# A change to a kernel

A Trainium2 kernel in raw Bass. Each change is traced through the code before it is run; then its result is given, and at the end why.

## The inputs

From the reference program:

~~~python
D_MODEL = 2048
BATCH = 1
SEQ = 256
DEPTH = 1
DEC_BATCH = 8
DEC_SEQ = 4
PAST_LEN = 256
PAGE_SIZE = 128
GDN_HEADS = 8
GDN_DK = 128
GDN_DV = 128
GDN_CONV = 4
GDN_CHUNK = 64
GDN_QK_W = GDN_HEADS * GDN_DK
GDN_V_W = GDN_HEADS * GDN_DV
DSA_HEADS = 8
DSA_KV_HEADS = 2
DSA_HEAD_DIM = 128
IDX_HEADS = 8
IDX_DIM = 64
IDX_SCALE = IDX_HEADS ** -0.5 * IDX_DIM ** -0.5
DSA_TOPK = 256
Q_BLOCK = 128
ROPE_THETA = 500000.0
ROPE_FRACTION = 4
D_FF = 5632
FFN_CONV = 3
NORM_EPS = 1e-6
kernel_name = "hybrid_gdn_dsa_convffn_decode_step"
~~~

The reference program's inputs, by name, type and shape:

~~~text
x_prompt: float32 [1, 256, 2048]
x_sample: float32 [8, 4, 2048]
c_prompt: float32 [1, 2048]
c_sample: float32 [8, 2048]
cache_k: float32 [1, 20, 128, 2, 128]
cache_v: float32 [1, 20, 128, 2, 128]
cache_idx_k: float32 [1, 20, 128, 64]
page_table: int32 [8, 2]
state_gdn: float32 [1, 8, 8, 128, 128]
state_gdn_conv: float32 [1, 8, 3, 3072]
state_ffn_conv: float32 [1, 8, 2, 11264]
w_ada: float32 [1, 2048, 12288]
b_ada: float32 [1, 12288]
g_norm1: float32 [1, 2048]
w_in: float32 [1, 2048, 10328]
w_gdn_conv: float32 [1, 4, 3072]
a_log: float32 [1, 8]
dt_bias: float32 [1, 8]
g_gdn_norm: float32 [1, 128]
w_gdn_out: float32 [1, 1024, 2048]
w_dsa_out: float32 [1, 1024, 2048]
w_o: float32 [1, 2048, 2048]
g_norm2: float32 [1, 2048]
w_up: float32 [1, 2048, 11264]
w_ffn_conv: float32 [1, 3, 11264]
b_ffn_conv: float32 [1, 11264]
w_down: float32 [1, 5632, 2048]
g_final: float32 [2048]
~~~

## The kernel

This version passes the check below. Parts that the changes do not touch are left out, as marked.

~~~python
from contextlib import ExitStack
import numpy as np
import concourse.bass as bass
from concourse import mybir
P = 128
D_MODEL, SEQ, DB, TS = 2048, 256, 8, 4
PAGE, PAST, NPOOL = 128, 256, 20
H, DK, CONV = 8, 128, 4
QH, KV, HD = 8, 2, 128
IH, ID = 8, 64
D_FF, FCONV = 5632, 3
ROPE_THETA, EPS = 500000.0, 1e-6
# ... lines 13 to 23 stand in the diff
NCH = FT // FC
LV = 7
L_S = PAST + TS
# ... lines 27 to 31 left out
V_BADA = 0
V_G1 = V_BADA + 6 * KT
V_G2 = V_G1 + KT
V_GF = V_G2 + KT
V_WC = V_GF + KT
V_WF = V_WC + CONV * QKV_T
# ... lines 38 to 55 stand in the diff
    c = {}
    c["ident"] = np.eye(P, dtype=f)
    c["ones"] = np.ones((P, P), f)
# ... lines 59 to 107 left out
def decoder_step(nc, A, O):
    f32, f32r, i32 = mybir.dt.float32, mybir.dt.float32r, mybir.dt.int32
    ALU, ACT, AX = mybir.AluOpType, mybir.ActivationFunctionType, mybir.AxisListType
    ds = bass.ds
    ctx = ExitStack()
    with ctx:
        base0 = ((nc.sbuf_base + 31) // 32) * 32
        class Place:
            def __init__(self, at):
                self.at = at
            def take(self, name, shape, dt=f32):
                size = 4 * int(np.prod(shape[1:]))
                t = nc.alloc_sbuf_tensor_at(name, shape, dt, offset=self.at)
                self.at += (size + 31) // 32 * 32
                return t
        fixed = Place(base0)
# ... lines 124 to 126 left out
        for name, size in CONST_SIZE.items():
            cv[name] = consts[:, off:off + size]
            off += size
        ident, ones = cv["ident"], cv["ones"]
# ... lines 131 to 135 left out
        causal = cv["causal"].rearrange("p (c k) -> p c k", c=2)
# ... lines 137 to 152 stand in the diff
        og_p = Place(rest_at)
# ... lines 154 to 156 left out
        qkv = pl.take("qkv", [P, QKV_T, N])
        z = pl.take("z", [P, Z_T, N])
        dsa_at = pl.at
# ... lines 160 to 165 stand in the diff
        cst = ip.take("cst", [P, QKV_T, HI_S + NS])
        cpt = ip.take("cpt", [P, QKV_T, CONV - 1])
# ... lines 168 to 173 left out
        np_ = Place(qkv_at)
        sq = np_.take("sq", [P, 2, N])
# ... lines 176 to 181 stand in the diff
        sqb = gp.take("sqb", [P, 2, N])
        nrm = gp.take("nrm", [P, 2, N])
        qk = gp.take("qk", [P, 2, N])
        rows_m = gp.take("rows_m", [H, 3, N])
        br = gp.take("br", [P, 3, N])
        e_p = gp.take("e_p", [P, 2, P])
# ... lines 188 to 202 stand in the diff
        r_s = gq.take("r_s", [NS, P])
        u_p = gq.take("u_p", [P, P])
# ... lines 205 to 215 left out
        dp = Place(ring_at)
        v_c = dp.take("v_c", [P, DB, PAST // PAGE, KV * HD])
        dq_ = Place(qkv_at)
        do_hi = dq_.take("do_hi", [P, QH, N], f32r)
# ... lines 220 to 227 stand in the diff
        wk_s = dr.take("wk_s", [NS, L_S])
        iw_t = dr.take("iw_t", [P, 2, IH])
# ... lines 230 to 232 left out
        assert dr.at <= rest_at, (dr.at, rest_at)
        dt_ = Place(tail_at)
# ... lines 235 to 242 stand in the diff
        q_m = dt2.take("q_m", [P, DB, NS])
# ... lines 244 to 273 left out
        bank = [ctx.enter_context(nc.psum_tensor(f"bank{i}", [P, 512], f32)) for i in range(8)]
        def sem(name):
# ... lines 276 to 282 stand in the diff
        const_in, x_in, x_back, out_done = sem("const_in"), sem("x_in"), sem("x_back"), sem("out_done")
        c_ready = sem("c_ready")
        sq_ready, sq_used, ssq_ready, rs_ready = sem("sq_ready"), sem("sq_used"), sem("ssq_ready"), sem("rs_ready")
        h_t, h_hi_ready, h_lo_ready = sem("h_t"), sem("h_hi_ready"), sem("h_lo_ready")
        conv_y, conv_used = sem("conv_y"), sem("conv_used")
        small_done = sem("small_done")
        row_dve, row_act, row_tr, row_end = sem("row_dve"), sem("row_act"), sem("row_tr"), sem("row_end")
        G = {n: sem("gdn_" + n) for n in (
            "sq ssq rowm bc nrm br qk gram kt e d t1 t1t x xs dt t kss ra rt rs u us kend qkd sa S1 ks rb sb o osq "
            "oss on sin spout ssout dve act").split()}
        X = {n: sem("dsa_" + n) for n in (
            "load rot rotd vt vtd iqm idx rel acc newk topk q rotq s m p pn pt ptm pts o on ot end outd ikn").split()}
        g_sig, mix_done = sem("g_sig"), sem("mix_done")
        x_done = sem("x_done")
        sil_done, act_ready, down_done = sem("sil_done"), sem("act_ready"), sem("down_done")
        y_ready = sem("y_ready")
        used = [0] * 4
        gbase = {}
        for name, groups, sets in (("ada1", 2 * KT // CT, 2), ("qkv", QKV_T // CT, 2), ("z", Z_T // CT, 2),
# ... lines 302 to 304 left out
            gbase[name] = list(used)
            for s_ in range(sets):
# ... lines 307 to 331 stand in the diff
            sp.wait_ge(G["spout"], 16 * H)
            sp.wait_ge(G["ssout"], 16 * H)
        @block.gpsimd
        def _(pool):
            for r in range(RAW):
                pool.sem_inc(raw_free[r], 1)
            pool.sem_inc(ring_free, RING)
# ... lines 339 to 351 stand in the diff
                        pool.wait_ge(h_hi_ready, i * 2 + base + s_ + 1)
                        k = i * 2 + s_
                        nc.gpsimd.tensor_tensor(h_lo[:, ds(k, 1), :].rearrange("p k n -> p (k n)"), hf[:, s_, :],
                                                h_hi[:, ds(k, 1), :].rearrange("p k n -> p (k n)").bitcast(f32),
                                                ALU.subtract).then_inc(h_lo_ready, 1)
            def run(name, first, count, per):
# ... lines 358 to 370 stand in the diff
            act.sem_inc(conv_used, 2)
# ... lines 372 to 378 stand in the diff
            act.dma_start(ptab[:, :], A["ptab"]).then_inc(X["load"], 16)
            def hi(name, j, i=0, per=0):
# ... lines 381 to 393 stand in the diff
                act.wait_ge(ssq_ready, n + 1)
                A_(rsb[:, :], bank[7][:, 0:N], ACT.Ln, bias=eps_c, scale=1.0 / D_MODEL)
                act.drain()
                A_(rsb[:, :], rsb[:, :], ACT.Exp, scale=-0.5).then_inc(rs_ready, 1)
            def h_round(base):
                with act.Fori(0, KT // 2) as i:
                    for s_ in range(2):
                        act.wait_ge(h_t, i * 2 + base + s_ + 1)
                        A_(h_hi[:, ds(i * 2 + s_, 1), :].rearrange("p k n -> p (k n)"), hf[:, s_, :],
                           ACT.Copy).then_inc(h_hi_ready, 1)
# ... lines 404 to 407 left out
            act.dma_start(cst[:, :, 0:HI_S], A["gdn_hist"].rearrange("p (t n) -> p t n", t=QKV_T)).then_inc(const_in, 16)
            LA = 2
# ... lines 410 to 462 left out
            act.dma_start(O["gdn_tail_s"].rearrange("p (t n) -> p t n", t=QKV_T), cst[:, :, HI_S + NS - HI_S:]).then_inc(out_done, 16)
            act.dma_start(O["gdn_tail_p"], cpt[:, :, :].rearrange("p t n -> p (t n)")).then_inc(out_done, 16)
            def g_load(h):
                act.dma_start(st_in[:, :, :].rearrange("p b n -> p (b n)"),
                              A["state"][ds(h, 1), :, :].rearrange("h p n -> (h p) n")).then_inc(G["sin"], 16)
            g_load(0)
            act.wait_ge(out_done, 32)
# ... lines 470 to 475 stand in the diff
                act.drain()
                A_(nrm[:, :, :], nrm[:, :, :], ACT.Exp, scale=-0.5).then_inc(G["nrm"], 1)
                act.wait_ge(G["bc"], h + 1)
                for m in range(3):
                    last = A_(br[:, m, :], bank[4 + m][:, 0:N], ACT.Copy)
                last.then_inc(G["br"], 1)
# ... lines 482 to 484 left out
                for l in range(1, LV):
                    act.wait_ge(G["x"], h * (LV - 1) + l)
# ... lines 487 to 492 stand in the diff
                        A_(r_s[:, :], bank[6][0:NS, P:2 * P], ACT.Copy)
                    A_(r_p[:, :], bank[6][:, 0:P], ACT.Copy).then_inc(G["rs"], 1)
                    act.wait_ge(G["u"], h * 2 + c + 1)
# ... lines 496 to 501 stand in the diff
                              st_out[:, :, :].rearrange("p b n -> p (b n)")).then_inc(G["ssout"], 16)
# ... lines 503 to 511 left out
            with ExitStack() as rs_:
                act.wait_ge(X["load"], 16)
                for b in range(DB):
                    for g in range(PAST // PAGE):
                        pid = act.value_load(ptab[0:1, 2 * b + g:2 * b + g + 1], min_val=0, max_val=NPOOL - 1)
                        act.dma_start(kt_c[:, b, :, PAGE * g:PAGE * (g + 1)],
                                      A["ck"][ds(pid, 1), :, :].rearrange("s p (k n) -> (s p) k n", k=KV)).then_inc(X["load"], 16)
# ... lines 519 to 523 left out
            act.dma_start(O["k"], dsa[:, QH:QH + KV, :].rearrange("p k n -> p (k n)")).then_inc(out_done, 16)
            act.dma_start(O["v"], dsa[:, QH + KV:QH + 2 * KV, :].rearrange("p k n -> p (k n)")).then_inc(out_done, 16)
# ... lines 526 to 531 left out
            A_(iw_s[:, :], bank[6][0:NS, 2 * IH:3 * IH], ACT.Copy, scale=IDX_SCALE).then_inc(X["vtd"], 1)
            for n in range(3 * IH):
# ... lines 534 to 538 left out
                else:
                    A_(rel[0:NS, n % 2, :], bank[2 + n % 2][0:NS, 0:L_S], ACT.Relu).then_inc(X["rel"], 1)
# ... lines 541 to 553 stand in the diff
                act.wait_ge(mix_done, i * 2 + g0 + 1)
                for c in range(CT):
                    last = A_(sg[:, which, c, :], bank[2 * bs + c][:, 0:N], ACT.Sigmoid)
                last.then_inc(g_sig, 1)
# ... lines 558 to 560 left out
            act.wait_ge(X["end"], QH)
# ... lines 562 to 575 left out
            bs, cnt = grp("out", 4, 4 * (KT // CT) - 1)
# ... lines 577 to 587 left out
            def ffn_silu(c0, q0, i):
                for c in range(CT):
                    t = i * FC + c0 + c
                    act.wait_ge(conv_y, QKV_T + i * FC + c0 + c + 1)
                    A_(fsil[:, c, :], fy[:, c, :], ACT.Silu,
                       bias=vec[:, ds(t + V_BF, 1)]).then_inc(sil_done, 1)
# ... lines 594 to 603 left out
            with act.Fori(0, NCH - 1) as i:
# ... lines 605 to 607 left out
                for j in range(4, 20):
                    hi("ffn", 16 + LA + j, i, 24)
# ... lines 610 to 616 stand in the diff
            act.dma_start(O["ffn_tail_p"], fpt[:, :, :].rearrange("p t n -> p (t n)")).then_inc(out_done, 16)
            norm_stats(2)
        @block.vector
        def _(dve):
            V = nc.vector
            T_, S_, STT, CP = V.tensor_tensor, V.tensor_scalar, V.scalar_tensor_tensor, V.tensor_copy
# ... lines 623 to 635 stand in the diff
# ... lines 636 to 736 left out
            def ada2(n, it):
                bs, cnt = grp("ada2", 1, n, it, 2)
                dve.wait_ge(grp_ready[bs], cnt + 1)
                cond(0, 2 * KT + (it * 2 + n) * CT).then_inc(grp_free[bs], 1)
            with dve.Fori(0, H) as h:
# ... lines 742 to 799 left out
# ... lines 800 to 806 stand in the diff
                    tv = tt[:, 0:w_, :].rearrange("p c n -> p (c n)")
                    T_(tv, tv, bank[5][:, 0:w_ * P], ALU.subtract)
# ... lines 809 to 825 left out
# ... lines 826 to 838 stand in the diff
                T_(o_b[:, :], o_b[:, :], row(z[:, ds(h, 1), :]), ALU.mult)
# ... lines 840 to 868 left out
            for n in range(3 * IH):
                dve.wait_ge(X["rel"], n + 1)
                h_ = n % IH
                if n < 2 * IH:
                    out_, in_, w_ = sc_p[:, n // IH, :], rel[:, n % 2, 0:SEQ], iw_t[:, n // IH, h_:h_ + 1]
# ... lines 874 to 913 left out
            with dve.Fori(0, QH) as h:
# ... lines 915 to 932 left out
                S_(stat[:, 0, 0:2], stat[:, 2, 0:2], -(HD ** -0.5), None, ALU.mult)
# ... lines 934 to 940 stand in the diff
# ... lines 941 to 951 left out
                for c in range(2):
                    S_(o_n[:, c, :], bank[7][:, c * P:(c + 1) * P], stat[:, 3, c:c + 1], None, ALU.mult)
# ... lines 954 to 965 stand in the diff
                for g0 in range(2):
                    for which in range(2):
                        bs, cnt = grp("out", 4, 4 * g0 + 2 + which, i, 8)
                        dve.wait_ge(g_sig, (i * 2 + g0) * 2 + which + 1)
                        dve.wait_ge(grp_ready[bs], cnt + 1)
# ... lines 971 to 993 left out
            with dve.Fori(0, 2) as i:
                for g in range(4):
                    bs, cnt = grp("wo", 4, g, i, 4)
# ... lines 997 to 1034 left out
            def ffn_down(g, idx, per):
                for m in range(KT // CT):
                    bs, cnt = grp("ffn", 4, g + m, idx, per)
# ... lines 1038 to 1055 left out
            with dve.Fori(0, KT // 2) as i:
                for s_ in range(2):
                    k = i * 2 + s_
                    xt = row(x[:, ds(k, 1), :])
                    last = STT(xt, xt, vec[:, ds(k + V_GF, 1)], rsb[:, :], ALU.mult, ALU.mult)
# ... lines 1061 to 1063 left out
        def _(pe):
            MM = nc.tensor.matmul
# ... lines 1066 to 1127 stand in the diff
                for g in range(2):
                    group("qkv", 2, g, 4 * g, 4, hh, hl, i, 2, 8)
# ... lines 1130 to 1137 left out
            for m, bk in ((0, 2), (3, 3)):
                for c in range(3):
                    w_ = P if c < 2 else NS
                    ins = tr(bank[bk][0:w_, c * H:(c + 1) * H], rows[:, m, c * P:c * P + w_], H)
            ins.then_inc(row_tr, 1)
            with pe.Fori(0, H) as h:
                def fill(n):
                    cond("ada2", n // 4, 4 * (n // 4), 1, h, 2, 8, only=n % 4)
                pe.wait_ge(G["rowm"], h + 1)
                pe.wait_ge(G["sq"], h + 1)
                MM(bank[2][:, 0:N], ones, sqb[:, 0, :], start=True, stop=True)
                MM(bank[3][:, 0:N], ones, sqb[:, 1, :], start=True, stop=True).then_inc(G["ssq"], 1)
# ... lines 1150 to 1156 stand in the diff
                       qk[:, :, c * P:(c + 1) * P], start=True, stop=True)
# ... lines 1158 to 1164 left out
                for b in range(DB):
                    v2 = lambda a: a.rearrange("p m (t b) -> p m t b", b=DB)[:, :, :, b]
# ... lines 1167 to 1173 stand in the diff
                tr(bank[3][0:NS, 2 * P:2 * P + NS], tt_s[:, 0, :], NS).then_inc(G["t1t"], 1)
                pe.wait_ge(G["ra"], h + 1)
                for l in range(1, LV):
                    pe.wait_ge(G["t"], h * LV + l)
                    for c in range(2):
                        if l == 1 and c == 1:
# ... lines 1180 to 1186 stand in the diff
                            MM(bank[6][0:NS, 0:NS], x_s[:, :], tt_s[:, 0, :], start=True, stop=True)
                        ins = MM(bank[5][:, c * P:(c + 1) * P], x_p[:, c, :], tt[:, c, :], start=True, stop=True)
                    if l < LV - 1:
                        for c in range(2):
                            ins = MM(bank[5][:, (2 + c) * P:(3 + c) * P], tt[:, c, :], x_p[:, c, :], start=True, stop=True)
                    ins.then_inc(G["dt"], 1)
                pe.wait_ge(G["t"], h * LV + LV)
# ... lines 1194 to 1202 left out
                MM(bank[2][:, SEQ:N], u_s[:, :], qkd_s[:, :], start=True, stop=True)
# ... lines 1204 to 1209 stand in the diff
                tr(bank[6][:, 0:P], r_t[:, :], P).then_inc(G["rt"], 1)
# ... lines 1211 to 1213 left out
# ... lines 1214 to 1219 stand in the diff
            turned = [(dsa[:, QH + m, :], 0) for m in range(KV)] + [(dsa[:, 12 + m, :], 1) for m in range(4)] + [(ikk[:, :], 1)]
            for n, (t_, kind) in enumerate(turned):
# ... lines 1222 to 1229 left out
            for c in range(3):
                w_ = P if c < 2 else NS
                ins = tr(bank[6][0:w_, c * IH:(c + 1) * IH], sm_iw[:, c * P:c * P + w_], IH)
            ins.then_inc(X["vt"], 1)
            pe.wait_ge(X["rotd"], len(turned))
            for n in range(3 * IH):
# ... lines 1236 to 1239 left out
                if n < 2 * IH:
                    c = n // IH
                    ins = MM(bank[2 + n % 2][:, 0:SEQ], dsa[pr, 12 + h_ // 2, c * P:(c + 1) * P], ikk[pr, 0:SEQ], start=True, stop=True)
                else:
                    if n == 2 * IH:
                        pe.wait_ge(X["newk"], 1)
                    for b in range(DB):
                        ins = MM(bank[2 + n % 2][0:NS, 0:L_S], iqm[pr, h_ // 2, b, :], ik_c[pr, b, :], start=(b == 0), stop=(b == DB - 1))
                ins.then_inc(X["idx"], 1)
            pe.wait_ge(X["rel"], 3 * IH)
            with pe.Fori(0, QH) as h:
                def fill(n):
# ... lines 1252 to 1259 stand in the diff
                MM(bank[3][:, P:P + SEQ], q_r[:, P:2 * P], kt_h[:, 0:SEQ], start=True, stop=True)
# ... lines 1261 to 1269 stand in the diff
                tr(bank[5][:, P:2 * P], s_p[:, P:2 * P], P)
                tr(bank[5][:, 2 * P:3 * P], s_p[:, 2 * P:3 * P], P)
# ... lines 1272 to 1278 stand in the diff
                MM(bank[7][:, 0:P], p_t[:, 0, :], vt(0), start=True, stop=True)
                MM(bank[7][:, P:2 * P], p_t[:, 1, :], vt(0), start=True, stop=False)
                MM(bank[7][:, P:2 * P], p_t[:, 2, :], vt(1), start=False, stop=True)
                for g in range(2):
# ... lines 1283 to 1294 stand in the diff
            with pe.Fori(0, 4) as i:
# ... lines 1296 to 1331 left out
def feature_major(a):
    t, f = a.shape
    return np.ascontiguousarray(a.reshape(t, f // P, P).transpose(2, 1, 0))
def columns(v):
    return v.reshape(-1, P).T
def kernel(**inputs):
    import concourse.bacc as bacc
    from concourse.bass_utils import run_bass_kernel_spmd
    I = {k: np.asarray(v) for k, v in inputs.items()}
# ... lines 1341 to 1344 left out
    small = np.concatenate([ik_w, ik_w, pad(a_w, 32), pad(b_w, 32), pad(iw_w, 64)], 1)
    parts = {}
# ... lines 1347 to 1358 left out
    for i in range(NCH):
        g0, v0 = up[2 * i], up[FT // 2 + 2 * i]
        g1, v1 = up[2 * i + 1], up[FT // 2 + 2 * i + 1]
# ... lines 1362 to 1375 stand in the diff
                               columns(I["g_gdn_norm"][0])], 1),
        "heads_v": np.stack([I["a_log"][0], I["dt_bias"][0]], 1),
# ... lines 1378 to 1413 left out
    c_ = np.ascontiguousarray
# ... lines 1415 to 1420 left out
~~~

## The check

Each version is built for the chip and then run in the instruction-level simulator with its race detector on. The run must end, and the outputs must be finite and agree with the reference within bounds. A version can fail by a data race, a semaphore race, a deadlock, NaN or inf, wrong values, a read of memory that it has not written, or a refusal by the build. The simulator fills memory that was never written with NaN and refuses most reads of bytes that still belong to an earlier tile.

## Change 1, to the kernel above

~~~diff
--- before.py
+++ after.py
@@ -13,11 +13,12 @@
 NS = DB * TS
 N = SEQ + NS
 NC = 1 + DB
+NCP = NC + NC % 2
 KT = D_MODEL // P
-NQC = 2 * SEQ // P - 2
 KS, CT = 4, 2
 SLOT = KS * CT * P
-RAW, RING = 4, 4
+RAW, RAW_A = 8, 4
+RING, RING_A = 4, 2
 QKV_T, Z_T, DSA_T = 3 * H, H, 16
 FT = D_FF // P
 FC = 4
@@ -38,18 +39,15 @@
 V_BF = V_WF + FCONV * 2 * FT
 V_GN = V_BF + 2 * FT
 V_ALL = V_GN + 1
-PHASES = [("ada1", 2 * KT // CT * (KT // KS), False), ("qkv", QKV_T // CT * (KT // KS), True),
-          ("z", Z_T // CT * (KT // KS), True), ("dsa", DSA_T // CT * (KT // KS), True),
-          ("small", KT // KS, True), ("ada2", 4 * KT // CT * (KT // KS), False),
-          ("out", (KT // CT) * (2 * (KT // KS) + 2 * (H // KS)), True),
-          ("wo", KT // CT * (KT // KS), True),
-          ("ffn", NCH * (2 * FC // CT * (KT // KS) + KT // CT), True)]
-BASE, SPLIT = {}, {}
-_b = _s = 0
-for _n, _c, _sp in PHASES:
-    BASE[_n], SPLIT[_n] = _b, _s
+PHASES = [("ada1", 2 * KT // CT * (KT // KS)), ("qkv", QKV_T // CT * (KT // KS)), ("z", Z_T // CT * (KT // KS)),
+          ("dsa", DSA_T // CT * (KT // KS)), ("small", KT // KS), ("ada2", 4 * KT // CT * (KT // KS)),
+          ("out", (KT // CT) * (2 * (KT // KS) + 2 * (H // KS))), ("wo", KT // CT * (KT // KS)),
+          ("ffn", NCH * (2 * FC // CT * (KT // KS) + KT // CT))]
+BASE = {}
+_b = 0
+for _n, _c in PHASES:
+    BASE[_n] = _b
     _b += _c
-    _s += _c * _sp
 NSLOTS = _b
 def constants():
     f = np.float32
@@ -137,16 +135,22 @@
         causal_s, sel, eps_c, one_c = cv["causal_s"], cv["sel"], cv["eps"], cv["one"]
         vec = fixed.take("vec", [P, V_ALL])
         ada = fixed.take("ada", [P, 6 * KT, NC])
-        cact = fixed.take("cact", [P, KT, NC])
+        cact = fixed.take("cact", [P, KT, 2, NCP], f32r)
         ptab = fixed.take("ptab", [1, DB * (PAST // PAGE)], i32)
         heads_v = fixed.take("heads_v", [H, 2])
         rsb = fixed.take("rsb", [P, N])
         h_hi = fixed.take("h_hi", [P, KT, N], f32r)
         h_lo = fixed.take("h_lo", [P, KT, N], f32r)
-        raw = fixed.take("raw", [P, RAW, KS, CT * P])
+        rest_a = Place(fixed.at).take("rest_a", [P, RAW_A, KS, CT * P], f32r)
+        raw_a = fixed.take("raw_a", [P, RAW_A, KS, CT * P])
+        hi_a = fixed.take("hi_a", [P, RING_A, KS, CT * P], f32r)
         ring_at = fixed.at
-        w_hi = fixed.take("w_hi", [P, RING, KS, CT * P], f32r)
-        w_lo = fixed.take("w_lo", [P, RING, KS, CT * P], f32r)
+        hi_b = fixed.take("hi_b", [P, RING - RING_A, KS, CT * P], f32r)
+        rest_b = Place(fixed.at).take("rest_b", [P, RAW - RAW_A, KS, CT * P], f32r)
+        raw_b = fixed.take("raw_b", [P, RAW - RAW_A, KS, CT * P])
+        raw = [raw_a[:, r, :, :] for r in range(RAW_A)] + [raw_b[:, r, :, :] for r in range(RAW - RAW_A)]
+        rest = [rest_a[:, r, :, :] for r in range(RAW_A)] + [rest_b[:, r, :, :] for r in range(RAW - RAW_A)]
+        w_hi = [hi_a[:, q, :, :] for q in range(RING_A)] + [hi_b[:, q, :, :] for q in range(RING - RING_A)]
         rest_at = fixed.at
         pl = Place(rest_at)
         x = pl.take("x", [P, KT, N])
@@ -160,6 +164,7 @@
         dsa = pl.take("dsa", [P, DSA_T, N])
         ikk = pl.take("ikk", [P, N])
         sm_iw = pl.take("sm_iw", [H, N])
+        rows_at = pl.at
         rows = pl.take("rows", [H, 4, N])
         tail_at = pl.at
         ip = Place(rest_at)
@@ -176,6 +181,7 @@
         ht = np_.take("ht", [P, 2, N])
         hf = np_.take("hf", [P, 2, N])
         amul = np_.take("amul", [P, KT, NC])
+        c_f = np_.take("c_f", [P, KT, NCP])
         gp = Place(ring_at)
         gc_t = gp.take("gc_t", [P, 3, H])
         ke_t = gp.take("ke_t", [P, 3, H])
@@ -188,15 +194,15 @@
         e_s = gp.take("e_s", [NS, NS])
         qkd_p = gp.take("qkd_p", [P, 2, P])
         qkd_s = gp.take("qkd_s", [NS, NS])
-        at_p = gp.take("at_p", [P, 2, P])
         at_s = gp.take("at_s", [NS, NS])
-        bt_p = gp.take("bt_p", [P, LV - 1, 2, P])
         bt_s = gp.take("bt_s", [NS, NS])
         tt = gp.take("tt", [P, 4, P])
         tt_s = gp.take("tt_s", [NS, 2, NS])
         x_p = gp.take("x_p", [P, 2, P])
         x_s = gp.take("x_s", [NS, NS])
         gq = Place(tail_at)
+        at_p = gq.take("at_p", [P, 2, P])
+        bt_p = gq.take("bt_p", [P, LV - 1, 2, P])
         r_t = gq.take("r_t", [P, P])
         r_ts = gq.take("r_ts", [P, NS])
         r_p = gq.take("r_p", [P, P])
@@ -220,8 +226,7 @@
         do_lo = dq_.take("do_lo", [P, QH, N], f32r)
         kt_c = dq_.take("kt_c", [P, DB, KV, L_S])
         assert dq_.at <= dsa_at
-        dr = Place(ring_at + 4 * DB * (PAST // PAGE) * KV * HD)
-        ik_c = dr.take("ik_c", [P, DB, L_S])
+        dr = Place(dp.at)
         sc_p = dr.take("sc_p", [P, 2, SEQ])
         wk_p = dr.take("wk_p", [P, 2, SEQ])
         sc_s = dr.take("sc_s", [NS, L_S])
@@ -235,8 +240,11 @@
         iqm = dt_.take("iqm", [P, 4, DB, NS])
         rel = dt_.take("rel", [P, 2, L_S])
         vtok = dt_.take("vtok", [P, 2, KV * HD])
-        bias_p = dt_.take("bias_p", [P, P + SEQ])
+        ik_c = dt_.take("ik_c", [P, DB, L_S])
         bias_s = dt_.take("bias_s", [NS, L_S])
+        dw = Place(rows_at)
+        bias_p = dw.take("bias_p", [P, P + SEQ])
+        assert dw.at <= tail_at
         du = Place(dsa_at + 12 * N * 4)
         dt2 = Place(tail_at)
         rtmp = dt2.take("rtmp", [P, N])
@@ -276,7 +284,8 @@
             return ctx.enter_context(nc.semaphore(name))
         raw_in = [sem(f"raw_in{i}") for i in range(RAW)]
         raw_free = [sem(f"raw_free{i}") for i in range(RAW)]
-        hi_ready, lo_ready = sem("hi_ready"), sem("lo_ready")
+        hi_ready = sem("hi_ready")
+        lo_ready, lo_dve = sem("lo_ready"), sem("lo_dve")
         ring_free = sem("ring_free")
         grp_ready = [sem(f"grp_ready{i}") for i in range(4)]
         grp_free = [sem(f"grp_free{i}") for i in range(4)]
@@ -307,25 +316,40 @@
                 used[s_] += groups // sets
         def grp(name, sets, g, i=0, per=0):
             return g % sets, gbase[name][g % sets] + g // sets + i * (per // sets)
+        stretches, uses = [], [0] * RAW
+        for first, end, size in ((0, BASE["ada2"], RAW), (BASE["ada2"], BASE["out"], RAW_A), (BASE["out"], NSLOTS, RAW)):
+            stretches.append((first, end, size, list(uses)))
+            for s_ in range(end - first):
+                uses[s_ % size] += 1
         def raw_at(name, j, i=0, per=0):
             s_ = BASE[name] + j
-            return s_ % RAW, s_ // RAW + i * (per // RAW)
+            first, _, size, before = next(t for t in stretches if t[0] <= s_ < t[1])
+            return (s_ - first) % size, before[(s_ - first) % size] + (s_ - first) // size + i * (per // size)
         def split_at(name, j, i=0, per=0):
-            s_ = SPLIT[name] + j
-            return s_ % RING, s_ + i * per
+            s_ = BASE[name] + j
+            return s_ % (RING_A if BASE["ada2"] <= s_ < BASE["out"] else RING), s_ + i * per
+        LO_DVE = BASE["qkv"] // 2
         block = ctx.enter_context(nc.Block())
         @block.sync
         def _(sp):
-            per = RAW
-            whole = NSLOTS // per
-            assert NSLOTS % per == 0
             def load(r, use, slot):
                 sp.wait_ge(raw_free[r], use + 1)
-                sp.dma_start(raw[:, r, :, :].rearrange("p k c -> p (k c)"),
+                sp.dma_start(raw[r].rearrange("p k c -> p (k c)"),
                              A["stream"][ds(slot, 1), :, :].rearrange("s p n -> (s p) n")).then_inc(raw_in[r], 16)
-            with sp.Fori(0, whole) as i:
-                for r in range(per):
-                    load(r, i, i * per + r)
+            for n, (first, end, size, before) in enumerate(stretches):
+                peel = 0
+                if n == 2:
+                    for r in range(size):
+                        if r == RAW_A:
+                            sp.wait_ge(X["end"], QH)
+                        load(r, before[r], first + r)
+                    peel = 1
+                loops = (end - first) // size
+                with sp.Fori(peel, loops) as i:
+                    for r in range(size):
+                        load(r, i + before[r], i * size + (first + r))
+                for r in range(end - first - loops * size):
+                    load(r, before[r] + loops, first + loops * size + r)
             sp.wait_ge(y_ready, KT // 2)
             sp.dma_start(O["y"], x[:, :, :].rearrange("p k n -> p (k n)")).then_inc(out_done, 16)
             sp.wait_ge(out_done, 16 * 8)
@@ -339,13 +363,10 @@
             pool.sem_inc(sq_used, 2)
             pool.sem_inc(h_lo_ready, 2)
             def lo(name, j, i=0, per=0):
-                r, use = raw_at(name, j, i, per)
+                r, _ = raw_at(name, j, i, per)
                 q, cnt = split_at(name, j, i, per)
                 pool.wait_ge(hi_ready, cnt + 1)
-                nc.gpsimd.tensor_tensor(w_lo[:, q, :, :], raw[:, r, :, :], w_hi[:, q, :, :].bitcast(f32),
-                                        ALU.subtract).then_inc(lo_ready, 1)
-                pool.wait_ge(lo_ready, cnt + 1)
-                pool.sem_inc(raw_free[r], 1)
+                nc.gpsimd.tensor_tensor(rest[r], raw[r], w_hi[q].bitcast(f32), ALU.subtract).then_inc(lo_ready, 1)
             def h_rest(base):
                 with pool.Fori(0, KT // 2) as i:
                     for s_ in range(2):
@@ -358,13 +379,19 @@
                 with pool.Fori(0, count // per) as i:
                     for j in range(per):
                         lo(name, first + j, i, per)
+            pool.wait_ge(c_ready, 1)
+            nc.gpsimd.tensor_tensor(cact[:, :, 1, :], c_f[:, :, :], cact[:, :, 0, :].bitcast(f32), ALU.subtract).then_inc(c_ready, 1)
+            with pool.Fori(0, LO_DVE // 4) as i:
+                for j in range(0, 8, 2):
+                    lo("ada1", j, i, 8)
             h_rest(0)
             run("qkv", 0, 48 + 16 + 32, 8)
             for j in range(KT // KS):
                 lo("small", j)
+            run("ada2", 0, 128, 8)
             run("out", 0, 96 + 32, 8)
             h_rest(KT)
-            run("ffn", 0, PHASES[-1][1], 8)
+            run("ffn", 0, NSLOTS - BASE["ffn"], 8)
         @block.scalar
         def _(act):
             A_ = nc.scalar.activation
@@ -372,7 +399,7 @@
             for g_ in range(4):
                 act.sem_inc(grp_free[g_], 1)
             act.dma_start(x[:, :, :].rearrange("p k n -> p (k n)"), A["x"]).then_inc(x_in, 16)
-            act.dma_start(cact[:, :, :].rearrange("p k n -> p (k n)"), A["c"]).then_inc(x_in, 16)
+            act.dma_start(c_f[:, :, :].rearrange("p k n -> p (k n)"), A["c"]).then_inc(x_in, 16)
             act.dma_start(consts[:, :], A["consts"]).then_inc(const_in, 16)
             act.dma_start(vec[:, :], A["vec"]).then_inc(const_in, 16)
             act.dma_start(heads_v[:, :], A["heads_v"]).then_inc(const_in, 16)
@@ -381,13 +408,18 @@
                 r, use = raw_at(name, j, i, per)
                 q, cnt = split_at(name, j, i, per)
                 act.wait_ge(raw_in[r], use * 16 + 16)
-                act.wait_ge(ring_free, cnt + 1)
-                A_(w_hi[:, q, :, :], raw[:, r, :, :], ACT.Copy).then_inc(hi_ready, 1)
+                act.wait_ge(ring_free, cnt + 1 + (RING - RING_A if name == "ada2" else 0))
+                A_(w_hi[q], raw[r], ACT.Copy).then_inc(hi_ready, 1)
             act.wait_ge(x_in, 32)
-            A_(cact[:, :, :], cact[:, :, :], ACT.Silu).then_inc(c_ready, 1)
+            A_(c_f[:, :, :], c_f[:, :, :], ACT.Silu)
+            act.drain()
+            A_(cact[:, :, 0, :], c_f[:, :, :], ACT.Copy).then_inc(c_ready, 1)
             def norm_stats(n):
                 with act.Fori(0, KT // 2) as i:
                     for s_ in range(2):
+                        if n == 0:
+                            for j in range(4):
+                                hi("ada1", 4 * s_ + j, i, 8)
                         act.wait_ge(sq_used, i * 2 + n * KT + s_ + 1)
                         A_(sq[:, s_, :], x[:, ds(i * 2 + s_, 1), :].rearrange("p k n -> p (k n)"),
                            ACT.Square).then_inc(sq_ready, 1)
@@ -470,6 +502,7 @@
             with act.Fori(0, H) as h:
                 A_(sqb[:, 0, :], qkv[:, ds(h, 1), :].rearrange("p k n -> p (k n)"), ACT.Square)
                 A_(sqb[:, 1, :], qkv[:, ds(h + H, 1), :].rearrange("p k n -> p (k n)"), ACT.Square).then_inc(G["sq"], 1)
+                hi("ada2", 0, h, 8)
                 act.wait_ge(G["ssq"], h + 1)
                 A_(nrm[:, 0, :], bank[2][:, 0:N], ACT.Ln, bias=eps_c)
                 A_(nrm[:, 1, :], bank[3][:, 0:N], ACT.Ln, bias=eps_c)
@@ -487,6 +520,7 @@
                     if l == 1:
                         A_(x_s[:, :], bank[4][0:NS, 2 * P:2 * P + NS], ACT.Copy)
                     A_(x_p[:, :, :].rearrange("p c n -> p (c n)"), bank[4][:, 0:2 * P], ACT.Copy).then_inc(G["xs"], 1)
+                    hi("ada2", l, h, 8)
                 for c in range(2):
                     act.wait_ge(G["rt"], h * 2 + c + 1)
                     if c == 0:
@@ -496,6 +530,7 @@
                     if c == 0:
                         A_(u_s[:, :], bank[6][0:NS, P:2 * P], ACT.Copy)
                     A_(u_p[:, :], bank[6][:, 0:P], ACT.Copy).then_inc(G["us"], 1)
+                hi("ada2", 7, h, 8)
                 act.wait_ge(G["o"], h + 1)
                 act.dma_start(O["state_p"][ds(h, 1), :, :].rearrange("h p n -> (h p) n"), st_p[:, :]).then_inc(G["spout"], 16)
                 act.dma_start(O["state_s"][ds(h, 1), :, :].rearrange("h p n -> (h p) n"),
@@ -541,13 +576,19 @@
             act.wait_ge(X["load"], 16 * (1 + 3 * DB * (PAST // PAGE)))
             sc_ = HD ** -0.5
             with act.Fori(0, QH) as h:
+                hi("ada2", 8 * H, h, 8)
+                hi("ada2", 8 * H + 1, h, 8)
                 act.wait_ge(X["m"], h + 1)
                 A_(s_p[:, 0:P], s_p[:, 0:P], ACT.Exp, bias=stat[:, 0, 0:1], scale=sc_, accum_out=stat[:, 1, 0:1])
                 A_(s_p[:, P:], s_p[:, P:], ACT.Exp, bias=stat[:, 0, 1:2], scale=sc_, accum_out=stat[:, 1, 1:2])
                 A_(s_s[:, :], s_s[:, :], ACT.Exp, bias=stat[0:NS, 0, 2:3], scale=sc_,
                    accum_out=stat[0:NS, 1, 2:3]).then_inc(X["p"], 1)
+                hi("ada2", 8 * H + 2, h, 8)
+                hi("ada2", 8 * H + 3, h, 8)
                 act.wait_ge(X["pt"], h + 1)
                 A_(p_t[:, :, :].rearrange("p c n -> p (c n)"), bank[5][:, 0:3 * P], ACT.Copy).then_inc(X["pts"], 1)
+                for j in range(4, 8):
+                    hi("ada2", 8 * H + j, h, 8)
             def gate_tiles(which, i, g0):
                 bs, cnt = grp("out", 4, 4 * g0 + which, i, 8)
                 act.wait_ge(grp_ready[bs], cnt + 1)
@@ -610,7 +651,7 @@
                 ffn_silu(2, 0, i + 1)
                 for j in range(20, 24):
                     hi("ffn", 16 + LA + j, i, 24)
-            for j in range(16 + LA + 24 * (NCH - 1), PHASES[-1][1]):
+            for j in range(16 + LA + 24 * (NCH - 1), NSLOTS - BASE["ffn"]):
                 hi("ffn", j)
             act.wait_ge(down_done, NCH * KT)
             act.dma_start(O["ffn_tail_s"].rearrange("p (t n) -> p t n", t=2 * FT), fst[:, :, NS:]).then_inc(out_done, 16)
@@ -623,13 +664,22 @@
             row = lambda a: a.rearrange("p k n -> p (k n)")
             def cond(base, tiles):
                 for c in range(CT):
-                    last = S_(row(ada[:, ds(tiles + c, 1), :]), bank[base + c][:, 0:NC], vec[:, ds(tiles + c + V_BADA, 1)], None, ALU.add)
+                    S_(row(ada[:, ds(tiles + c, 1), :]), bank[base + c][:, NCP:NCP + NC], vec[:, ds(tiles + c + V_BADA, 1)], None, ALU.add)
+                dve.drain()
+                for c in range(CT):
+                    a_ = row(ada[:, ds(tiles + c, 1), :])
+                    last = T_(a_, bank[base + c][:, 0:NC], a_, ALU.add)
                 return last
             dve.sem_inc(mix_done, 1)
             dve.wait_ge(x_in, 32)
             dve.wait_ge(const_in, 48)
             with dve.Fori(0, KT // CT) as i:
                 for g in range(2):
+                    for j in (4 * g + 1, 4 * g + 3):
+                        r, _ = raw_at("ada1", j, i, 8)
+                        q, n = split_at("ada1", j, i, 8)
+                        dve.wait_ge(hi_ready, n + 1)
+                        T_(rest[r], raw[r], w_hi[q].bitcast(f32), ALU.subtract).then_inc(lo_dve, 1)
                     bs, cnt = grp("ada1", 2, g, i, 2)
                     dve.wait_ge(grp_ready[bs], cnt + 1)
                     cond(2 * bs, (i * 2 + g) * CT).then_inc(grp_free[bs], 1)
@@ -800,7 +850,7 @@
                 dve.drain()
                 dve.sem_inc(G["t"], 1)
                 for l in range(1, LV):
-                    if l == 3:
+                    if l == 5:
                         ada2(0, h)
                     dve.wait_ge(G["dt"], h * (LV - 1) + l)
                     w_ = 4 if l < LV - 1 else 2
@@ -826,13 +876,13 @@
                 for m, bk in enumerate((5, 7)):
                     so = st_out[:, 4 * m:4 * m + 4, :].rearrange("p b n -> p (b n)")
                     T_(so, so, bank[bk][:, :], ALU.add)
-                ada2(1, h)
                 dve.wait_ge(G["sb"], h + 1)
                 STT(st_p[:, :], st_p[:, :], br[:, 2, SEQ - 1:SEQ], bank[3][:, 0:P], ALU.mult, ALU.add)
                 CP(o_b[:, 0:SEQ], bank[2][:, 0:SEQ])
                 T_(o_b[:, SEQ:], bank[2][:, SEQ:N], o_add[:, :], ALU.add)
                 dve.drain()
                 dve.sem_inc(G["o"], 1)
+                ada2(1, h)
                 dve.wait_ge(G["on"], h + 1)
                 STT(o_b[:, :], o_b[:, :], vec[:, V_GN:V_GN + 1], nrm[:, 0, :], ALU.mult, ALU.mult)
                 dve.drain()
@@ -934,7 +984,6 @@
                 S_(stat[0:NS, 0, 2:3], stat[0:NS, 2, 2:3], -(HD ** -0.5), None, ALU.mult)
                 dve.drain()
                 dve.sem_inc(X["m"], 1)
-                ada2(0, h + H)
                 dve.wait_ge(X["p"], h + 1)
                 T_(pn[:, :].rearrange("p (t b) -> p t b", b=DB), s_s[:, PAST:].unsqueeze(2).to_broadcast([NS, TS, DB]),
                    smask[0:NS, 3, :].rearrange("p (t b) -> p t b", b=DB), ALU.mult)
@@ -954,12 +1003,13 @@
                 S_(o_ns[:, :], bank[2][0:NS, 0:P], stat[0:NS, 3, 2:3], None, ALU.mult)
                 dve.drain()
                 dve.sem_inc(X["on"], 1)
-                ada2(1, h + H)
+                ada2(0, h + H)
                 dve.wait_ge(X["ot"], h + 1)
                 CP(row(do_hi[:, ds(h, 1), :]), bank[3][:, 0:N])
                 dve.drain()
                 T_(row(do_lo[:, ds(h, 1), :]), bank[3][:, 0:N], row(do_hi[:, ds(h, 1), :]).bitcast(f32), ALU.subtract)
                 dve.drain()
+                ada2(1, h + H)
                 dve.sem_inc(X["end"], 1)
             dve.wait_ge(out_done, 16 * 5)
             with dve.Fori(0, 4) as i:
@@ -1066,62 +1116,84 @@
             row = lambda a: a.rearrange("p k n -> p (k n)")
             def tr(out, in_, n):
                 return nc.tensor.transpose(out, in_, ident[0:n, 0:n])
+            def wait_rest(name, j, i, per):
+                _, cnt = split_at(name, j, i, per)
+                if name != "ada1":
+                    pe.wait_ge(lo_ready, cnt + (1 - LO_DVE))
+                elif j % 2 == 0:
+                    pe.wait_ge(lo_ready, i * (per // 2) + (j // 2 + 1))
+                else:
+                    pe.wait_ge(lo_dve, i * (per // 2) + (j // 2 + 1))
             def cond(name, g, j0, sets, i=0, per_g=0, per_j=0, only=None):
                 bs, cnt = grp(name, sets, g, i, per_g)
                 if only is None or only == 0:
                     pe.wait_ge(grp_free[bs], cnt + 1)
                 for s_ in range(KT // KS) if only is None else (only,):
-                    r, use = raw_at(name, j0 + s_, i, per_j)
-                    pe.wait_ge(raw_in[r], use * 16 + 16)
+                    j = j0 + s_
+                    r, use = raw_at(name, j, i, per_j)
+                    q, n = split_at(name, j, i, per_j)
+                    pe.wait_ge(hi_ready, n + 1)
                     for k in range(KS):
                         for c in range(CT):
-                            kk = s_ * KS + k
-                            last = MM(bank[2 * bs + c][:, 0:NC], raw[:, r, k, c * P:(c + 1) * P], cact[:, kk, :],
-                                      start=(kk == 0), stop=(kk == KT - 1))
+                            last = MM(bank[2 * bs + c][:, 0:2 * NCP], w_hi[q][:, k, c * P:(c + 1) * P],
+                                      cact[:, s_ * KS + k, :, :].rearrange("p m n -> p (m n)"),
+                                      start=(s_ == 0 and k == 0), stop=False)
+                    last.then_inc(ring_free, 1)
+                    wait_rest(name, j, i, per_j)
+                    for k in range(KS):
+                        for c in range(CT):
+                            last = MM(bank[2 * bs + c][:, 0:NCP], rest[r][:, k, c * P:(c + 1) * P],
+                                      cact[:, s_ * KS + k, 0, :], start=False, stop=(s_ * KS + k == KT - 1))
                     last.then_inc(raw_free[r], 1)
                     if s_ == KT // KS - 1:
                         pe.wait_ge(raw_free[r], use + 2)
                         pe.sem_inc(grp_ready[bs], 1)
-            def slot(name, j, hi_of, lo_of, banks, first, last_, i=0, per=0, done=None):
+            def slot(name, j, hi_of, lo_of, banks, first, last_, i=0, per=0):
+                r, _ = raw_at(name, j, i, per)
                 q, cnt = split_at(name, j, i, per)
                 pe.wait_ge(hi_ready, cnt + 1)
                 for k in range(KS):
                     for c in range(CT):
-                        w_ = w_hi[:, q, k, c * P:(c + 1) * P]
+                        w_ = w_hi[q][:, k, c * P:(c + 1) * P]
                         MM(banks[c][:, 0:N], w_, hi_of(k), start=(first and k == 0), stop=False)
-                        MM(banks[c][:, 0:N], w_, lo_of(k), start=False, stop=False)
-                pe.wait_ge(lo_ready, cnt + 1)
+                        ins = MM(banks[c][:, 0:N], w_, lo_of(k), start=False, stop=False)
+                ins.then_inc(ring_free, 1)
+                wait_rest(name, j, i, per)
                 for k in range(KS):
                     for c in range(CT):
-                        ins = MM(banks[c][:, 0:N], w_lo[:, q, k, c * P:(c + 1) * P], hi_of(k),
+                        ins = MM(banks[c][:, 0:N], rest[r][:, k, c * P:(c + 1) * P], hi_of(k),
                                  start=False, stop=(last_ and k == KS - 1))
-                if done is not None:
-                    ins.then_inc(done, 1)
-                return ins
+                ins.then_inc(raw_free[r], 1)
             def group(name, sets, g, j0, nslots, hi_t, lo_t, i=0, per_g=0, per_j=0, k0=0):
                 bs, cnt = grp(name, sets, g, i, per_g)
                 banks = (bank[2 * bs], bank[2 * bs + 1])
                 pe.wait_ge(grp_free[bs], cnt + 1)
                 for s_ in range(nslots):
-                    ins = slot(name, j0 + s_, lambda k: hi_t(s_ * KS + k), lambda k: lo_t(s_ * KS + k), banks,
-                               s_ == 0, s_ == nslots - 1, i, per_j, ring_free)
-                q, c_ = split_at(name, j0 + nslots - 1, i, per_j)
-                pe.wait_ge(ring_free, c_ + 1 + RING)
+                    slot(name, j0 + s_, lambda k: hi_t(s_ * KS + k), lambda k: lo_t(s_ * KS + k), banks,
+                         s_ == 0, s_ == nslots - 1, i, per_j)
+                r, use = raw_at(name, j0 + nslots - 1, i, per_j)
+                pe.wait_ge(raw_free[r], use + 2)
                 pe.sem_inc(grp_ready[bs], 1)
             hh, hl = (lambda k: h_hi[:, k, :]), (lambda k: h_lo[:, k, :])
+            def norm_part(n, s_, i=0):
+                pe.wait_ge(sq_ready, 2 * i + (n * KT + s_ + 1))
+                MM(bank[7][:, 0:N], ones, sq[:, s_ % 2, :], start=(s_ == 0), stop=(s_ == KT - 1)).then_inc(sq_used, 1)
             def norm_sum_all(n):
-                for s_ in range(KT):
-                    pe.wait_ge(sq_ready, n * KT + s_ + 1)
-                    ins = MM(bank[7][:, 0:N], ones, sq[:, s_ % 2, :], start=(s_ == 0), stop=(s_ == KT - 1))
-                    ins.then_inc(sq_used, 1)
+                for s_ in range(KT if n else 0):
+                    norm_part(n, s_)
                 pe.wait_ge(sq_used, (n + 1) * KT + 2)
                 pe.sem_inc(ssq_ready, 1)
             pe.wait_ge(const_in, 48)
+            pe.wait_ge(c_ready, 2)
+            def ada1_pair(first, i=0):
+                for g in range(2):
+                    cond("ada1", first + g, 4 * (first + g), 2, i, 2, 8)
+                    norm_part(0, first + g, i)
+            ada1_pair(0)
+            with pe.Fori(0, KT // CT - 2) as i:
+                ada1_pair(2, i)
+            ada1_pair(KT - 2)
             norm_sum_all(0)
-            pe.wait_ge(c_ready, 1)
-            with pe.Fori(0, KT // CT) as i:
-                for g in range(2):
-                    cond("ada1", g, 4 * g, 2, i, 2, 8)
             pe.wait_ge(h_lo_ready, KT + 2)
             pe.wait_ge(h_hi_ready, KT)
             with pe.Fori(0, 6) as i:
@@ -1150,7 +1222,6 @@
                 for m in range(3):
                     ins = MM(bank[4 + m][:, 0:N], ones[0:H, :], rows_m[:, m, :], start=True, stop=True)
                 ins.then_inc(G["bc"], 1)
-                fill(0)
                 pe.wait_ge(G["qk"], h + 1)
                 for c in range(2):
                     MM(bank[2][:, c * 2 * P:(c + 1) * 2 * P].rearrange("p (m n) -> p m n", m=2), qk[:, 1, c * P:(c + 1) * P],
@@ -1167,7 +1238,6 @@
                     ins = MM(v2(bank[6][:, 0:2 * NS].rearrange("p (m n) -> p m n", m=2)), st_in[:, b, :], v2(qk[:, :, SEQ:]),
                              start=True, stop=True)
                 ins.then_inc(G["kss"], 1)
-                fill(1)
                 pe.wait_ge(G["t1"], h + 1)
                 for c in range(2):
                     tr(bank[3][:, c * P:(c + 1) * P], tt[:, c, :], P)
@@ -1180,7 +1250,7 @@
                             MM(bank[4][0:NS, 2 * P:2 * P + NS], bt_s[:, :], tt_s[:, 1, :], start=True, stop=True)
                         ins = MM(bank[4][:, c * P:(c + 1) * P], bt_p[:, l - 1, c, :], tt[:, 2 + c, :], start=True, stop=True)
                     ins.then_inc(G["x"], 1)
-                    fill(l + 1)
+                    fill(l - 1)
                     pe.wait_ge(G["xs"], h * (LV - 1) + l)
                     for c in range(2):
                         if l == 1 and c == 1:
@@ -1204,6 +1274,7 @@
                 for b in range(DB):
                     ins = MM(bank[5 if b < 4 else 7][:, (b % 4) * P:(b % 4 + 1) * P], kmask[:, b, :], u_s[:, :], start=True, stop=True)
                 ins.then_inc(G["sa"], 1)
+                fill(6)
                 pe.wait_ge(G["S1"], h + 1)
                 MM(bank[4][:, 0:P], st_p[:, :], qk[:, 1, P:2 * P], start=True, stop=True).then_inc(G["ks"], 1)
                 pe.wait_ge(G["rb"], h + 1)
@@ -1214,6 +1285,7 @@
                 MM(bank[2][:, P:2 * P], st_p[:, :], qdec[:, :], start=True, stop=False)
                 MM(bank[2][:, P:2 * P], u_p[:, :], qkd_p[:, 1, :], start=False, stop=True)
                 MM(bank[3][:, 0:P], kend[:, 1, :], u_p[:, :], start=True, stop=True).then_inc(G["sb"], 1)
+                fill(7)
                 pe.wait_ge(G["osq"], h + 1)
                 MM(bank[7][:, 0:N], ones, sqb[:, 0, :], start=True, stop=True).then_inc(G["oss"], 1)
                 pe.wait_ge(G["dve"], h + 1)
@@ -1252,8 +1324,6 @@
                     cond("ada2", 2 * H + n // 4, 8 * H + 4 * (n // 4), 1, h, 2, 8, only=n % 4)
                 kv = (h >> 2).with_bounds(min_val=0, max_val=KV - 1)
                 MM(bank[2][:, 0:N], rotm[:, 0, :], row(dsa[:, ds(h, 1), :]), start=True, stop=True).then_inc(X["rotq"], 1)
-                fill(0)
-                fill(1)
                 pe.wait_ge(X["q"], h + 1)
                 kt_h = row(dsa[:, ds(kv + QH, 1), :])
                 MM(bank[3][:, 0:P], q_r[:, 0:P], kt_h[:, 0:P], start=True, stop=True)
@@ -1261,9 +1331,8 @@
                 for b in range(DB):
                     ins = MM(bank[4][0:NS, 0:L_S], q_m[:, b, :], row(kt_c[:, b, ds(kv, 1), :]), start=(b == 0), stop=(b == DB - 1))
                 ins.then_inc(X["s"], 1)
-                fill(2)
-                fill(3)
-                fill(4)
+                fill(0)
+                fill(1)
                 pe.wait_ge(X["p"], h + 1)
                 pe.wait_ge(X["pn"], h + 1)
                 tr(bank[5][:, 0:P], s_p[:, 0:P], P)
@@ -1272,7 +1341,7 @@
                 for g in range(2):
                     tr(bank[6][:, g * NS:(g + 1) * NS], s_s[:, g * PAGE:(g + 1) * PAGE], NS)
                 tr(bank[6][0:NS, 2 * NS:3 * NS], pn[:, :], NS).then_inc(X["pt"], 1)
-                fill(5)
+                fill(2)
                 pe.wait_ge(X["pts"], h + 1)
                 pe.wait_ge(X["ptm"], h + 1)
                 vt = lambda c: vtok[:, c, ds(kv * HD, HD)]
@@ -1283,12 +1352,15 @@
                     for b in range(DB):
                         MM(bank[2][0:NS, 0:P], p_tm[:, g, b, :], v_c[:, b, g, ds(kv * HD, HD)], start=(g == 0 and b == 0), stop=False)
                 MM(bank[2][0:NS, 0:P], pn_t[:, :], vtok_s[:, ds(kv * HD, HD)], start=False, stop=True).then_inc(X["o"], 1)
-                fill(6)
-                fill(7)
+                fill(3)
+                fill(4)
                 pe.wait_ge(X["on"], h + 1)
                 for c in range(2):
                     tr(bank[3][:, c * P:(c + 1) * P], o_n[:, c, :], P)
                 tr(bank[3][:, SEQ:N], o_ns[:, :], NS).then_inc(X["ot"], 1)
+                fill(5)
+                fill(6)
+                fill(7)
                 pe.wait_ge(X["end"], h + 1)
             oh, ol = (lambda k: og_hi[:, k, :]), (lambda k: og_lo[:, k, :])
             dh, dl = (lambda k: do_hi[:, k, :]), (lambda k: do_lo[:, k, :])
@@ -1362,14 +1434,14 @@
         seq += [g0, v0] + ([dn[:, i - 1]] if i else []) + [g1, v1]
     seq.append(dn[:, NCH - 1])
     parts["ffn"] = np.concatenate(seq)
-    stream = np.concatenate([parts[n] for n, _, _ in PHASES])
+    stream = np.concatenate([parts[n] for n, _ in PHASES])
     assert stream.shape == (NSLOTS, P, SLOT)
     time_major = lambda a: a.transpose(1, 0, 2).reshape(-1, a.shape[-1])
     c = constants()
     A = {
         "stream": stream,
         "x": feature_major(np.concatenate([I["x_prompt"][0], time_major(I["x_sample"])])).reshape(P, -1),
-        "c": feature_major(np.concatenate([I["c_prompt"], I["c_sample"]])).reshape(P, -1),
+        "c": feature_major(np.concatenate([I["c_prompt"], I["c_sample"], np.zeros((NCP - NC, D_MODEL), np.float32)])).reshape(P, -1),
         "consts": np.concatenate([c[n].reshape(P, -1) for n in CONST_SIZE], 1),
         "vec": np.concatenate([columns(I["b_ada"][0]), columns(I["g_norm1"][0]), columns(I["g_norm2"][0]), columns(I["g_final"]),
                                columns(I["w_gdn_conv"][0]), columns(I["w_ffn_conv"][0]), columns(I["b_ffn_conv"][0]),
~~~

### Trace

1. Hunks in diff order.
   - Constants: `NCP` = 10, RAW 8 (`RAW_A` 4), RING 4 (`RING_A` 2). PHASES loses its flag, and ada slots are now split too.
   - SBUF: `cact` becomes f32r hi and lo. `rest_*` aliases `raw_*` at one offset. `w_lo` is gone. `hi_b` and `raw_b` lie from `ring_at`. `c_f` is new, and `at_p`, `bt_p`, `ik_c` and `bias_p` move.
   - Semaphores: `lo_dve` is new. `raw_at` works by stretches, and `split_at` counts every slot.
   - SP: three stretches, the last peeled with a wait on `X["end"]`.
   - Pool: `lo` writes `rest[r]` in place, and it gains the `cact` lo part, the ada1 even slots and ada2.
   - Act: `hi` covers ada1 and ada2, interleaved.
   - DVE: `cond` sums two column halves, and DVE makes the odd rests of ada1. The `ada2` calls move.
   - PE: `cond` and `slot` increment `ring_free` after the hi matmuls and `raw_free` after the rest matmuls. ada1 is interleaved with the norm sum, and the fills move.
   - Host: `c` is padded to 10 columns.

2. Slot numbers. ada1 is 0–63, qkv 64–111, z 112–127, dsa 128–159, small 160–163, ada2 164–291, out 292–387, wo 388–419, ffn 420–683. The stretches are 164 slots over 8, 128 over 4, and 392 over 8. Uses before stretch 2 are 21 for r0–3 and 20 for r4–7. Before stretch 3 they are 53 and 20. SP loads 20 rounds plus 4 slots, then 32 rounds, then a peel plus rounds 1–48. `load(r, i + before[r], ...)` waits for `raw_free >= use+1`, with one initial increment and one per use. The numbers agree.

3. Rest counts. Pool does ada1 j = 0, 2, 4, 6 for 8 trips, which is 32 increments. PE waits for `i * (per // 2) + (j // 2 + 1)`: slot 0 gives 1, slot 8 (j=8, i=0) gives 5, and slot 62 (j=62) gives 32. DVE's odd slots count the same on `lo_dve`. Slot 64 waits for 64 + 1 - 32 = 33, Pool's first increment after ada1. These counts are sound.

4. `c_f`: DMA, Silu, `act.drain()`, then Copy with `c_ready` 1. Pool waits for 1, subtracts and makes it 2, and PE waits for 2. The padding columns are sent by the host. Nothing unwritten is read.

5. `cond` on PE. The hi matmul writes columns 0:20 and the rest matmul adds to 0:10, with a start only at `s_ == 0 and k == 0` per bank. DVE adds columns 10:19 to the bias, drains, then adds 0:9. Each `T_` has one PSUM input, as the PSUM page of the Trainium skill requires of VectorE. The value is hi·c_hi + hi·c_lo + rest·c_hi.

6. Can the rest overwrite `raw[r]` too early? The Act copy reads `raw[r]` and then raises `hi_ready`. Pool or DVE waits for `cnt + 1` before writing in place. The next DMA into r waits for `raw_free`, raised by the rest matmul that followed `wait_rest`. The raw buffer is guarded on every side.

7. Who guards `w_hi[q]`? It has two readers. PE reads it in the hi matmuls. Pool reads it in `tensor_tensor(rest[r], raw[r], w_hi[q].bitcast(f32), ALU.subtract)`, as does DVE for odd ada1 slots. The next writer is Act's `A_(w_hi[q], raw[r], ACT.Copy)`, behind `act.wait_ge(ring_free, cnt + 1 ...)` and `raw_in`. So does `ring_free` cover both readers?

8. Formerly `slot` passed `ring_free` to `done` on the last w_lo matmul, after `pe.wait_ge(lo_ready, cnt + 1)`, so the count implied that the subtraction had ended. Now `last.then_inc(ring_free, 1)` in `cond` and `ins.then_inc(ring_free, 1)` in `slot` both stand before `wait_rest(...)`.

9. First trips by hand.
   - Pool puts `ring_free` at 4. Act copies slots 0–3 into q 0–3 (`hi_ready` 4), then waits for `sq_used >= 1`, met by Pool's initial 2, and squares.
   - Act comes to slot 4, q = 0, and waits for `ring_free >= 5`. PE gives the fifth increment after slot 0's eight hi matmuls. They needed only `hi_ready >= 1`, `c_ready >= 2`, `const_in` and `grp_free`.
   - Pool's subtraction for slot 0 waits for `hi_ready >= 1`, reads `w_hi[0]` and raises `lo_ready` to 1. PE looks at that only after its fifth increment.
   - Act may therefore write `w_hi[0]` for slot 4 while Pool still reads it for slot 0.

10. Could another edge order them? Slot 4's `raw_in` is for r = 4, first use, which needs only the initial `raw_free[4]`. The `c_ready` edge from Pool precedes its slot 0 subtraction. `sq_used` was met by initial increments. Act waits on no `lo_ready`, `lo_dve` or `raw_free`. No path runs from Pool's read to Act's write.

11. Middle and late slots. For qkv slot 68 (q 0), the wait for 69 asks only for slot 64's hi matmuls, and raw r = 4 needs slot 60, so Pool's read for slot 64 stays open. In ada2 slot 166 (q 0) waits for 169, the hi matmuls of slot 164. Its raw r = 2 asks for slot 162. The same gap exists with ring 2. DVE's odd slot 1 against Act's slot 5 also needs a look: Act waits for `ring_free >= 6`. PE's slot 1 follows `wait_rest` of slot 0, which covers Pool's slot 0 but not DVE's slot 1. That correlation closes each slot's predecessor, never the slot itself.

12. Ring change at ada2: slot 164 waits for 167, so slots up to 162 are done, and q 0 was slot 160's. For out, slot 292 waits only for 293 although q 0 last held slot 290. The visible `act.wait_ge(X["end"], QH)` follows DVE's last `ada2(1, h + H)`, though the place of the first out `hi` is left out.

13. Deadlock in the GDN loop? `fill(0)` at l=1 needs hi 0, issued early. `fill(l - 1)` needs hi l-1, issued after xs(l-1). Hi 6 needs slot 4, filled at l=5. Hi 7 comes before the wait for `G["o"]`, and `fill(7)` comes after sb. DVE frees group 0 at l=5 before its dt wait, and PE reaches `fill(4)` after t(5). No cycle appears.

14. DSA loop: hi 0 and 1 come first, hi 2 and 3 follow fills 0 and 1, and hi 4–7 come after pts. DVE's `ada2(0)` after `on` frees the banks that `fill(4)` waits for, and `ada2(1)` after `ot` matches fills 5–7. It runs through.

15. Space: the ring area is 24576 bytes, and fixed weight buffers stay at 49152. The tail sums cannot be formed from the printed lines, nor can the extent of `du` below `bias_p`.

16. Weighing. Counts, values and progress hold where printed. The unordered pair is Act writing `w_hi[q]` against Pool (or DVE) reading it. It is present from slot 4 on every schedule, and the race detector should meet it in ada1, before any value is compared. Space in unseen lines is the lesser risk. The forecast is a data race.

Verdict before the run: it fails with a data race (chance of passing: 5 in 100).

### Result

The version failed with a data race.

~~~text
RaceCondition: Single-core race (core 0)
WRITE(hi_a_60) without proper synchronization with prior op READ(hi_a_60) which is Pool instruction #7, but this WRITE is only synchronized with Pool instructions through #6.
Prior Instruction I-414 :  PL TensorTensor wait:S[hi_ready]>=R[Pool_tmp_411] out=[dt.float32r@rest_a_58_set:[[4096, 128], [1, 1024]]] in=[dt.float32@raw_a_59_set:[[4096, 128], [1, 1024]], dt.float32@hi_a_60_set:[[2048, 128], [1, 1024]]] op=AluOpType.subtract  update:S[lo_ready]++1
Current Instruction I-734 : ACT Activation wait:S[ring_free]>=R[Activation_tmp_731] out=[dt.float32r@hi_a_60_set:[[2048, 128], [1, 1024]]] in=[dt.float32@raw_b_63_set:[[4096, 128], [1, 1024]], 0, 1, 0] func=ActivationFunctionType.Copy  update:S[hi_ready]++1
~~~

## Trying a fix

Steps 8 to 10 found this fault. Pool instruction #7 is I-414, reading `hi_a_60`; Act's I-734 overwrites it from `raw_b_63` behind `ring_free`. The count must also cover the subtraction. Raising it at the first rest matmul, after `wait_rest`, does so in `cond` and `slot`.

~~~diff
--- before.py
+++ after.py
@@ -1139,5 +1139,4 @@
                                       cact[:, s_ * KS + k, :, :].rearrange("p m n -> p (m n)"),
                                       start=(s_ == 0 and k == 0), stop=False)
-                    last.then_inc(ring_free, 1)
                     wait_rest(name, j, i, per_j)
                     for k in range(KS):
@@ -1145,4 +1144,6 @@
                             last = MM(bank[2 * bs + c][:, 0:NCP], rest[r][:, k, c * P:(c + 1) * P],
                                       cact[:, s_ * KS + k, 0, :], start=False, stop=(s_ * KS + k == KT - 1))
+                            if k == 0 and c == 0:
+                                last.then_inc(ring_free, 1)
                     last.then_inc(raw_free[r], 1)
                     if s_ == KT // KS - 1:
@@ -1158,5 +1159,4 @@
                         MM(banks[c][:, 0:N], w_, hi_of(k), start=(first and k == 0), stop=False)
                         ins = MM(banks[c][:, 0:N], w_, lo_of(k), start=False, stop=False)
-                ins.then_inc(ring_free, 1)
                 wait_rest(name, j, i, per)
                 for k in range(KS):
@@ -1164,4 +1164,6 @@
                         ins = MM(banks[c][:, 0:N], rest[r][:, k, c * P:(c + 1) * P], hi_of(k),
                                  start=False, stop=(last_ and k == KS - 1))
+                        if k == 0 and c == 0:
+                            ins.then_inc(ring_free, 1)
                 ins.then_inc(raw_free[r], 1)
             def group(name, sets, g, j0, nslots, hi_t, lo_t, i=0, per_g=0, per_j=0, k0=0):
~~~

The first rest matmul follows all hi matmuls in PE order and the wait on `lo_ready` or `lo_dve`, so its increment covers every reader of `w_hi[q]`. Each slot still gives one increment, and no space changes. In ada2, `hi` l needs fill l-2, which PE issues earlier, so no new cycle appears. The remaining risk is a second fault at a region reused in left-out lines, such as the first out slots or the moved tiles. A pass is likelier than not. Chance of passing: 77 in 100.

The patched version passed the check.

The run confirms that the counts, the loops and the space hold in the simulator with the later release; the patched version was not run on a chip. The patch cures the fault. It gives up one overlap: Act's next copy into `w_hi[q]` can no longer run beside the subtraction that reads it. Both printed release places, `cond` and `slot`, are mended, though neither hunk was tested alone.

## Why change 1 failed

The deciding rule comes from the code: the next write into a buffer must be ordered after every reader, by the release or by another edge. In the passing kernel `slot` raised `ring_free` on the last w_lo matmul, after `pe.wait_ge(lo_ready, cnt + 1)`. The outputs on a chip could be wrong (not run): engines order themselves only by semaphores, and a late Pool read would subtract the wrong slot's hi part.

The trace in hindsight. The forecast before the first run was right. Steps 8 and 9 decided it: two readers of `w_hi[q]`, one covered by `ring_free`, with slot 4 waiting for 5 while slot 0's subtraction is open. The recount gives the same values: 4 + 1 = 5 for slot 4, 4 + 65 = 69 for slot 68, 4 + 165 = 169 for slot 166, 65 - 32 = 33 for slot 64. The message settles the ada1 Pool pair; the DVE pair and slot 68 are not named by it, but the same repair covers them. Whether slot 68 raced also rests on Act's left-out lines. Step 11 is false about slot 166. Act issues `hi("ada2", 2, h, 8)` only after `act.wait_ge(G["x"], h * (LV - 1) + l)` for l = 2, and PE raises that count after `fill(0)`, whose `wait_rest` covers Pool's read for slot 164. The gap with ring 2 is in the DSA loop instead: slot 230 waits for 230 + 3 = 233, which is 4 + 229 and asks only for slot 228's hi matmuls, and Act's wait for `X["m"]` rests on `X["s"]`, which PE raises before `fill(0)`. The message does not name that pair either; the repair covers it. The pass of the patched version, with the same layout and loops, also bears out steps 13 to 15 in the simulator. Step 12 rested partly on left-out lines for the first out `hi`.

To carry over. When a buffer's release increment moves ahead of a wait, list every engine that still reads the buffer and check that the next write is ordered after the completion of each read, by that increment or by another edge, and not only after the reads of the engine that issues it.
